# A change to a kernel

A Trainium2 kernel in Tile for eight cores. Each change is traced through the code before it is run; then its result is given, and at the end why.

## The inputs

From the reference program:

~~~python
D_MODEL = 1024
BATCH = 1
SEQ = 1024
DEPTH = 2
MIX_WIDTH = D_MODEL
M_HEADS = 4
M_HEAD_DIM = (MIX_WIDTH // 2) // M_HEADS
M_WIDTH = M_HEADS * M_HEAD_DIM
A_HEADS = 8
A_HEAD_DIM = (MIX_WIDTH - M_WIDTH) // A_HEADS
A_WIDTH = A_HEADS * A_HEAD_DIM
D_FF = 4 * D_MODEL
CONV_WIDTH = 5
M_CHUNK = 64
DILATED_PATTERNS = ((128, 1), (512, 4), (2048, 16))
BAND_BLOCK = 64
ROPE_THETA = 10000.0
NORM_EPS = 1e-6
NEG_INF = -1e30
IN_SPLITS = (M_WIDTH, M_WIDTH, M_WIDTH, M_WIDTH, 2 * M_HEADS, 2 * M_HEADS, A_WIDTH, A_WIDTH, A_WIDTH)
IN_WIDTH = 4 * M_WIDTH + 4 * M_HEADS + 3 * A_WIDTH
kernel_name = "hybrid_mlstm_dilated_attn_encoder"
_drawn_inputs = setup_float32
def setup_float32(seed: int = 0) -> dict:
    key = jax.random.key(0)
    ks = jax.random.split(key, 13)
    f32 = jnp.float32
    nrm = lambda k, shape: jax.random.normal(k, shape, f32)
    x = nrm(ks[0], (BATCH, SEQ, D_MODEL))
    norm1_g = 1.0 + 0.02 * nrm(ks[1], (DEPTH, D_MODEL))
    w_in = nrm(ks[2], (DEPTH, D_MODEL, IN_WIDTH)) * D_MODEL ** -0.5
    conv_w = nrm(ks[3], (DEPTH, CONV_WIDTH, 2 * M_WIDTH)) * CONV_WIDTH ** -0.5
    gate_i_b = 0.1 * nrm(ks[4], (DEPTH, 2 * M_HEADS))
    gate_f_b = (jnp.tile(jnp.linspace(3.0, 6.0, M_HEADS, dtype=f32), 2)[None, :]
                + 0.1 * nrm(ks[5], (DEPTH, 2 * M_HEADS)))
    head_norm_g = 1.0 + 0.02 * nrm(ks[6], (DEPTH, M_WIDTH))
    w_out = nrm(ks[7], (DEPTH, MIX_WIDTH, D_MODEL)) * MIX_WIDTH ** -0.5
    norm2_g = 1.0 + 0.02 * nrm(ks[8], (DEPTH, D_MODEL))
    w_up = nrm(ks[9], (DEPTH, D_MODEL, D_FF)) * D_MODEL ** -0.5
    w_down = nrm(ks[10], (DEPTH, D_FF, D_MODEL)) * D_FF ** -0.5
    final_g = 1.0 + 0.02 * nrm(ks[11], (D_MODEL,))
    return {"x": x, "norm1_g": norm1_g, "w_in": w_in, "conv_w": conv_w,
            "gate_i_b": gate_i_b, "gate_f_b": gate_f_b, "head_norm_g": head_norm_g,
            "w_out": w_out, "norm2_g": norm2_g, "w_up": w_up, "w_down": w_down,
            "final_g": final_g}
def setup_float32(seed=0):
    import zlib
    import numpy as np
    out = dict(_drawn_inputs(seed))
    spreads = {}
    factors = {'norm1_g': 3.377,
     'gate_i_b': 25.262,
     'head_norm_g': 5.574,
     'final_g': 8.077,
     'norm2_g': 3.002}
    for name, (base, spread) in spreads.items():
        noise = np.random.default_rng([zlib.crc32(name.encode()), seed]).standard_normal(out[name].shape)
        drawn = base * np.exp(spread * noise) if base else spread * noise
        out[name] = __import__('jax').numpy.asarray(drawn.astype(out[name].dtype))
    for name, factor in factors.items():
        out[name] = (out[name] * factor).astype(out[name].dtype)
    return out
def setup_inputs():
    return {k: jnp.asarray(v).astype(jnp.bfloat16) for k, v in setup_float32(0).items()}
~~~

## The kernel

This version passes the check below.

~~~python
import math
import numpy as np
import ml_dtypes
import concourse.bass as bass
from concourse import mybir
BF = mybir.dt.float16
WB = mybir.dt.bfloat16
F32 = mybir.dt.float32
AF = mybir.ActivationFunctionType
OP = mybir.AluOpType
AX = mybir.AxisListType
GROUPS = [list(range(8))]
EPS = 1e-6
BIG = 1e30
LNS = -0.5 * math.log(128.0)
NB = 8
def input_shard_spec():
    eight = ("core_a", "core_b", "hbm")
    return {
        "w_up": (None, None, eight),
        "w_down": (None, eight, None),
    }
def _tables():
    bf = ml_dtypes.bfloat16
    t = {}
    eye = np.eye(128, dtype=np.float32)
    rot = np.zeros((128, 128), np.float32)
    for base in (0, 64):
        for d in range(32):
            rot[base + d + 32, base + d] = -1.0
            rot[base + d, base + d + 32] = 1.0
    shift = np.zeros((128, 64), np.float32)
    for d in range(64):
        shift[64 + d, d] = 1.0
    inv = 10000.0 ** (-np.arange(32, dtype=np.float64) / 32)
    ang = inv[:, None] * np.arange(1024)[None, :]
    qscale = np.repeat([-0.125, 1.0], 64)[:, None]
    cos = np.tile(np.cos(ang), (4, 1)) * qscale
    sin = np.tile(np.sin(ang), (4, 1)) * qscale
    t["ibw"] = np.concatenate([eye, np.ones((128, 128), np.float32)], 1).astype(bf)
    perm = np.concatenate([eye[:, r::4] for r in range(4)], 1).T
    t["cbf"] = np.concatenate([eye, rot, shift, cos, sin, perm], 1).astype(np.float16)
    s = np.arange(128)
    triu = (s[:, None] <= s[None, :]).astype(np.float32)
    tril = (s[:, None] >= s[None, :]).astype(np.float32)
    ones = np.ones((128, 128), np.float32)
    mf = np.where(triu > 0, 0.0, -BIG)
    mb = np.where(tril > 0, 0.0, -BIG)
    r = np.repeat(np.arange(4), 32)
    u = np.tile(np.arange(32), 4)
    i = 4 * u + r
    nat = np.concatenate([np.arange(0, 128), np.arange(128, 192), np.arange(-64, 0)])
    win = np.where(np.abs(i[:, None] - nat[None, :]) <= 64, 0.0, BIG)
    win_first = win.copy()
    win_first[:, 192:] = BIG
    win_last = win.copy()
    win_last[:, 128:192] = BIG
    xs = np.arange(480)
    delta = u[:, None] - (xs[None, :] - 224)
    c = (np.abs(delta) <= 64).astype(np.float64) + (delta % 4 == 0)
    cls = np.where(c > 0, -np.log(np.maximum(c, 1.0)), BIG)
    pad = np.zeros((128, 1024), np.float32)
    t["cf32"] = np.concatenate([eye, triu, tril, ones, mf, mb], 1).astype(np.float32)
    t["mask"] = np.concatenate([win_first, win, win_last, cls, pad], 1).astype(np.float32)
    seln = np.zeros((8, 40, 8, 128), np.float32)
    selc = np.zeros((8, 40, 8), np.float32)
    selr = np.zeros((8, 40, 2, 128), np.float32)
    mneg = np.zeros((8, 128, 2), np.float32)
    for p in range(8):
        oh = p & 1
        for d in range(2):
            for k in range(4):
                seln[p, 32 * d + 4 * oh + k, d * 4 + k, :] = -1.0
                selc[p, 32 * d + 4 * oh + k, d * 4 + k] = 1.0
        if oh:
            selr[p, 3, 0, :] = 1.0
            mneg[p, :, 0] = 1.0
        else:
            selr[p, 32 + 4, 1, :] = 1.0
            mneg[p, :, 1] = 1.0
    t["sel"] = np.concatenate([seln.reshape(8, 40, -1), selc, selr.reshape(8, 40, -1)], 2).astype(np.float32)
    t["mneg"] = mneg
    return t
def kernel(tc, ins, outs):
    nc = tc.nc
    V, S, G, T = nc.vector, nc.scalar, nc.gpsimd, nc.tensor
    tabs = _tables()
    dr = {k: nc.inline_tensor(v, name="tab_" + k) for k, v in tabs.items()}
    pid = nc.partition_id()
    head = pid // 2
    oh = pid % 2
    out = outs[0]
    import contextlib
    with contextlib.ExitStack() as ctx:
        cst = ctx.enter_context(tc.sbuf_pool(name="cst", bufs=1))
        wp = ctx.enter_context(tc.sbuf_pool(name="wp", bufs=1))
        ap = ctx.enter_context(tc.sbuf_pool(name="ap", bufs=1))
        sp = ctx.enter_context(tc.sbuf_pool(name="sp", bufs=2))
        pp = ctx.enter_context(tc.psum_pool(name="pp", bufs=8))
        BUFS = {"mm": 2, "sc": 2, "pn": 1}
        ptb = pp.tile([128, 1024], BF, tag="ptb", name="ptb", bufs=1)
        misc = pp.tile([128, 512], F32, tag="misc", name="misc", bufs=1)
        turn = {"pt": 0, "pv": 0, "sm": 0}
        def ps(name="ps", dt=F32, tag="mm"):
            if tag in BUFS:
                n = 1024 if tag == "pn" else 512
                return pp.tile([128, n if dt == F32 else 2 * n], dt, tag=tag, name=name, bufs=BUFS[tag])
            t = turn[tag] = 1 - turn[tag]
            if tag == "pt":
                return ptb[:, 512 * t:512 * t + 512]
            o = 128 * t + (256 if tag == "sm" else 0)
            v = misc[:, o:o + 128]
            return v if dt == F32 else v.bitcast(dt)
        xT = [cst.tile([128, 8, 64], F32, name=f"xT{p}") for p in range(2)]
        xin = ap.tile([128, 1024], WB, tag="qk", name="xin")
        nc.sync.dma_start(out=xin[:], in_=ins["x"][0].rearrange("(h t) f -> h t f", h=2)[:, bass.ds(pid * 64, 64), :])
        ibw = cst.tile([128, 256], WB, name="ibw")
        nc.scalar.dma_start(out=ibw[:], in_=dr["ibw"][:, :])
        rows1 = cst.tile([16, 128], WB, name="rows1")
        nc.scalar.dma_start(out=rows1[:], in_=ins["norm1_g"].rearrange("l (k p) -> (l k) p", p=128))
        epsc = cst.tile([128, 1], F32, name="epsc")
        V.memset(epsc[:], EPS)
        jk0 = cst.tile([128, 1], F32, name="jk0")
        S.activation(jk0[:], epsc[:], AF.Abs_reciprocal_sqrt)
        gb = cst.tile([128, 2, 2, 8], WB, name="gb")
        nc.scalar.dma_start(out=gb[:, :, 0, :], in_=ins["gate_i_b"][:, :].unsqueeze(0).broadcast_to([128, 2, 8]))
        nc.scalar.dma_start(out=gb[:, :, 1, :], in_=ins["gate_f_b"][:, :].unsqueeze(0).broadcast_to([128, 2, 8]))
        rows = cst.tile([46, 128], WB, name="rows")
        cbf = cst.tile([128, 2496], BF, name="cbf")
        IB, ROT, SHF = cbf[:, 0:128], cbf[:, 128:256], cbf[:, 256:320]
        COS, SIN, PERM = cbf[:, 320:1344], cbf[:, 1344:2368], cbf[:, 2368:2496]
        cf = cst.tile([128, 768], F32, name="cf")
        IF, TRIU, TRIL, ONES, MKF, MKB = [cf[:, 128 * j:128 * j + 128] for j in range(6)]
        msk = cst.tile([128, 1984], F32, name="msk")
        sel = cst.tile([40, 1288], F32, name="sel")
        msel = cst.tile([128, 2], F32, name="msel")
        WQ, WK, WO, WA, WV, WG, WOUT, WUP, WDN = [], [], [], [], [], [], [], [], []
        def small_loads():
            cw = ins["conv_w"].rearrange("l t (q h p) -> (l t) q h p", q=2, p=128)
            nc.sync.dma_start(out=rows[0:16, :], in_=ins["norm2_g"].rearrange("l (k p) -> (l k) p", p=128))
            nc.sync.dma_start(out=rows[16:36, :], in_=cw[:, :, bass.ds(head, 1), :].rearrange("x q h p -> x q (h p)"))
            nc.sync.dma_start(out=rows[36:38, :], in_=ins["head_norm_g"].rearrange("l (h p) -> l h p", p=128)[:, bass.ds(head, 1), :].rearrange("l h p -> l (h p)"))
            nc.sync.dma_start(out=rows[38:46, :], in_=ins["final_g"].rearrange("(k p) -> k p", p=128))
        def load_win(l):
            wi = ins["w_in"][l].rearrange("(k p) c -> p k c", p=128)
            wq = wp.tile([128, 8, 128], WB, name=f"wq{l}")
            wk = wp.tile([128, 8, 128], WB, name=f"wk{l}")
            wo = wp.tile([128, 8, 128], WB, name=f"wo{l}")
            wa = wp.tile([128, 8, 128], WB, name=f"wa{l}")
            wv = wp.tile([128, 8, 192], WB, name=f"wv{l}")
            wg = wp.tile([128, 8, 16], WB, name=f"wg{l}")
            d = [nc.sync.dma_start(out=wv[:, :, 0:128], in_=wi[:, :, bass.ds(head * 128 + 1024, 128)]),
                 nc.sync.dma_start(out=wv[:, :, 128:192], in_=wi[:, :, bass.ds(pid * 64 + 3088, 64)]),
                 nc.sync.dma_start(out=wg[:], in_=wi[:, :, 2048:2064]),
                 nc.sync.dma_start(out=wa[:, :, 0:64], in_=wi[:, :, bass.ds(pid * 64 + 2064, 64)]),
                 nc.sync.dma_start(out=wa[:, :, 64:128], in_=wi[:, :, bass.ds(pid * 64 + 2576, 64)])]
            if l == 0:
                small_loads()
            d.append(nc.sync.dma_start(out=wk[:], in_=wi[:, :, bass.ds(head * 128 + 512, 128)]))
            d2 = [nc.sync.dma_start(out=wq[:], in_=wi[:, :, bass.ds(head * 128, 128)]),
                  nc.sync.dma_start(out=wo[:], in_=wi[:, :, bass.ds(head * 128 + 1536, 128)])]
            for lst, w in ((WQ, wq), (WK, wk), (WO, wo), (WA, wa), (WV, wv), (WG, wg)):
                lst.append(w)
            return d, d2
        def load_wout(l):
            wout = wp.tile([128, 8, 1024], WB, tag="wout", name=f"wout{l}")
            WOUT.append(wout)
            return [nc.sync.dma_start(out=wout[:], in_=ins["w_out"][l].rearrange("(k p) c -> p k c", p=128))]
        def load_wmlp(l):
            wup = wp.tile([128, 8, 512], WB, tag="wup", name=f"wup{l}")
            wdn = wp.tile([128, 4, 1024], WB, tag="wdn", name=f"wdn{l}")
            WUP.append(wup)
            WDN.append(wdn)
            return [nc.sync.dma_start(out=wup[:], in_=ins["w_up"][l].rearrange("(k p) c -> p k c", p=128)),
                    nc.sync.dma_start(out=wdn[:], in_=ins["w_down"][l].rearrange("(k p) c -> p k c", p=128))]
        def after(dmas, inst):
            for d in dmas:
                tc.add_manual_dep(d.ins, getattr(inst, "name", None) or inst.ins.name, mybir.DependencyInfo(mybir.DependencyClass.Sync, mybir.DependencyReason.DATA), reason="load order")
        early, late = load_win(0)
        mid = [early.pop(),
               nc.sync.dma_start(out=cbf[:], in_=dr["cbf"][:, :]),
               nc.sync.dma_start(out=cf[:], in_=dr["cf32"][:, :])]
        mid += [nc.sync.dma_start(out=sel[:], in_=dr["sel"][bass.ds(pid, 1), :, :].rearrange("o r c -> (o r) c")),
                nc.sync.dma_start(out=msel[:], in_=dr["mneg"][bass.ds(pid, 1), :, :].rearrange("o r c -> (o r) c"))]
        late += [nc.sync.dma_start(out=msk[:, 0:1248], in_=dr["mask"][:, 0:1248])]
        cols = cst.tile([128, 62], F32, name="cols")
        pr = ps("pr", WB, "sm")
        T.transpose(pr[:, 0:16], rows1[:], ibw[0:16, 0:16])
        V.tensor_copy(cols[:, 0:16], pr[:, 0:16])
        px = ps("px", WB)
        for k in range(8):
            T.transpose(px[:, 128 * k:128 * k + 128], xin[:, 128 * k:128 * k + 128], ibw[:, 0:128])
        for p in range(2):
            (S.copy if p else V.tensor_copy)(xT[p][:], px[:].rearrange("q (k t) -> q k t", k=8)[:, :, 64 * p:64 * p + 64])
        sqt = {}
        def norm_a(p, g, name):
            sq = sp.tile([128, 8, 64], WB, tag="sq", name=name + "sq")
            gx = sp.tile([128, 8, 64], F32, tag="gx", name=name + "gx")
            for h_ in range(2):
                S.activation(sq[:, 4 * h_:4 * h_ + 4, :], xT[p][:, 4 * h_:4 * h_ + 4, :], AF.Square)
            V.tensor_tensor(gx[:], xT[p][:], g.unsqueeze(2).broadcast_to([128, 8, 64]), OP.mult)
            sqt[p] = (sq, gx)
        def norm_b(p, out_ap, name):
            sq, gx = sqt.pop(p)
            pss = ps(name + "ss", tag="sm")
            for k in range(8):
                T.matmul(pss[:, 0:64], lhsT=ibw[:, 128:256], rhs=sq[:, k, :], start=k == 0, stop=k == 7)
            rs = sp.tile([128, 64], F32, tag="rs", name=name + "rs")
            S.activation(rs[:], pss[:, 0:64], AF.Abs_reciprocal_sqrt, bias=epsc[:, 0:1], scale=1.0 / 1024)
            return V.tensor_tensor(out_ap, gx[:], rs[:].unsqueeze(1).broadcast_to([128, 8, 64]), OP.mult)
        hTs = {}
        Ag = ap.tile([128, 2, 8, 16], F32, name="Ag")
        def gate_msg(l):
            pg = ps("pg", tag="sm")
            for p in range(2):
                for k in range(8):
                    T.matmul(pg[0:64, 16 * p:16 * p + 16], lhsT=hTs[p][:, k, :], rhs=WG[l][:, k, :], start=k == 0, stop=k == 7)
            gs = sp.tile([64, 2, 16], F32, tag="gs", name="gs")
            V.tensor_tensor(gs[:], pg[0:64, 0:32].rearrange("q (p g) -> q p g", p=2), gb[0:64, l, :, :].rearrange("q i g -> q (i g)").unsqueeze(1).broadcast_to([64, 2, 16]), OP.add)
            S.activation(gs[:, :, 8:16], gs[:, :, 8:16], AF.Softplus, scale=-1.0)
            with tc.collective(replica_groups=GROUPS, shared_outs=[Ag[:]], sems=1, stream="gates") as cc:
                (r,) = cc.sems
                inc = 0
                for h_ in range(2):
                    for p in range(2):
                        inc += cc.remote_dma_broadcast_einops(Ag[64 * h_:64 * h_ + 64, p], gs[:, p, :], remote_sem=r, repeat="R p f -> S p R f")
                cc.wait_inc(r, inc, acquire=[Ag[:]], expected_ns=10000 if l == 0 else 5000)
        def gather(buf, p, name):
            hT = sp.tile([128, 8, 64], BF, tag="hT", name=name + "hT")
            last = norm_b(p, hT[:], name)
            hTs[p] = hT
            dst = buf[:, :, p, :, :]
            with tc.collective(replica_groups=GROUPS, shared_outs=[dst], sems=1, stream=f"g{p}") as cc:
                (r,) = cc.sems
                inc = cc.remote_dma_broadcast_einops(dst, hT[:], remote_sem=r, repeat="R p k f -> S p k R f")
                sent = nc.cur_bb.bb.instructions[-1]
                cc.wait_inc(r, inc, acquire=[dst], expected_ns=4500)
            return last, sent
        hAb = [ap.tile([128, 8, 2, 8, 64], BF, name="hA"), ap.tile([128, 8, 2, 8, 64], BF, name="h2A")]
        last = None
        for p in range(2):
            norm_a(p, cols[:, 0:8], f"n1_0{p}")
            last, sent = gather(hAb[0], p, f"n1_0{p}")
        gate_msg(0)
        late += load_wout(0) + load_wmlp(0)
        after(mid, last)
        pending = [late]
        pr = ps("pr", WB, "sm")
        T.transpose(pr[:, 0:46], rows[:], ibw[0:46, 0:46])
        V.tensor_copy(cols[:, 16:62], pr[:, 0:46])
        negh = cst.tile([128, 4], F32, name="negh")
        V.memset(negh[:], -0.5)
        lns = cst.tile([128, 1], F32, name="lns")
        V.memset(lns[:], LNS)
        onec = cst.tile([128, 8], F32, name="onec")
        V.memset(onec[:], 1.0)
        nbig = cst.tile([40, 128], F32, name="nbig")
        V.memset(nbig[:], -BIG)
        G64 = cst.tile([128, 2, 32], F32, name="G64")
        V.memset(G64[:], 0.0)
        cm = cst.tile([40, 128], F32, name="cm")
        V.memset(cm[:], 0.0)
        offr = cst.tile([1, 40], F32, name="offr")
        V.memset(offr[:], -BIG)
        ex = cst.tile([128, 2, 8], F32, name="ex")
        V.memset(ex[:], 0.0)
        v_aug = cst.tile([128, 8, 129], BF, name="v_aug")
        V.memset(v_aug[:, :, 128:129], 1.0)
        avx = cst.tile([128, 8, 64], BF, name="avx")
        V.memset(avx[:], 0.0)
        mq_p = cst.tile([128, 516], BF, name="mq_p")
        mk_p = cst.tile([128, 1028], BF, name="mk_p")
        V.memset(mk_p[:, 0:2], 0.0)
        V.memset(mk_p[:, 1026:1028], 0.0)
        halfI = cst.tile([128, 128], BF, name="halfI")
        V.tensor_scalar(halfI[:], ibw[:, 0:128], 0.5, None, OP.mult)
        diag = cst.tile([128, 20, 128], BF, name="diag")
        for l in range(2):
            G.tensor_tensor(diag[:, 10 * l:10 * l + 10], halfI[:].unsqueeze(1).broadcast_to([128, 10, 128]),
                            cols[:, 32 + 10 * l:42 + 10 * l].unsqueeze(2).broadcast_to([128, 10, 128]), OP.mult)
        ov = out[0].rearrange("(h r t) (c f) -> c h t r f", h=2, r=8, c=2)
        oAs, stores = [], []
        def finish_piece(l, p):
            if l == 0:
                last, sent = gather(hAb[0], p, f"n1_1{p}")
                if p == 1:
                    pending.append(load_wmlp(1))
                return sent
            if not oAs:
                oAs.append(ap.tile([128, 2, 8, 512], WB, tag="hA", name="oA"))
            oA = oAs[0]
            yT = sp.tile([128, 8, 64], WB, tag="hT", name="yT")
            norm_b(p, yT[:], f"fin{p}")
            py = ps("py", WB)
            yn = sp.tile([128, 512], WB, tag="t1", name="yn")
            for k in range(8):
                T.transpose(py[64 * (k // 4):64 * (k // 4) + 64, 128 * (k % 4):128 * (k % 4) + 128], yT[:, k, :], ibw[:, 0:128])
            V.tensor_copy(yn[:], py[:, 0:512])
            with tc.collective(replica_groups=GROUPS, shared_outs=[oA[:, p]], sems=1, stream=f"g{p}") as cc:
                (r,) = cc.sems
                inc = cc.remote_dma_broadcast_einops(oA[:, p], yn[:], remote_sem=r, repeat="R p f -> S p R f")
                sent = nc.cur_bb.bb.instructions[-1]
                cc.wait_inc(r, inc, acquire=[oA[:, p]], expected_ns=4500)
            stores.append([nc.sync.dma_start(out=ov[c, p], in_=oA[64 * c:64 * c + 64, p]) for c in range(2)])
            return sent
        def layer(l, between=()):
            hA = hAb[0]
            hflat = hA[:].rearrange("p k h R f -> p k (h R f)")
            cyc = [0]
            def mmps(name):
                cyc[0] += 1
                return ps(name, tag=("mm", "sc")[cyc[0] % 2])
            avn = ap.tile([128, 8, 64], BF, name="avn")
            gl = ap.tile([128, 4, 8], F32, name="gl")
            qk = ap.tile([128, 1024], BF, tag="qk", name="qk")
            kT = ap.tile([64, 1024], BF, name="kT")
            qT = ap.tile([128, 1024], BF, name="qT")
            def nat(R):
                p = mmps("pnat")
                pv = p[:, 0:384].rearrange("p (a c) -> p a c", a=2)
                for a in range(2):
                    for k in range(8):
                        T.matmul(pv[:, a, :], lhsT=hflat[:, k, 128 * (R + a):128 * (R + a) + 128], rhs=WV[l][:, k, :], start=k == 0, stop=k == 7)
                S.copy(v_aug[:, R:R + 2, 0:128], pv[:, :, 0:128])
                V.tensor_copy(avn[:, R:R + 2, :], pv[:, :, 128:192])
            def qk_a(hh):
                sl = slice(512 * hh, 512 * hh + 512)
                p = mmps("pqk")
                for k in range(8):
                    T.matmul(p[:], lhsT=WA[l][:, k, :], rhs=hflat[:, k, sl], start=k == 0, stop=k == 7)
                S.copy(qk[:, sl], p[:])
            def qk_b(hh):
                sl = slice(512 * hh, 512 * hh + 512)
                p = mmps("prot")
                T.matmul(p[:], lhsT=ROT, rhs=qk[:, sl], start=True, stop=True)
                t1 = sp.tile([128, 512], BF, tag="t1", name="t1")
                V.tensor_tensor(t1[:], qk[:, sl], COS[:, sl], OP.mult)
                t2 = sp.tile([128, 512], BF, tag="t2", name="t2")
                V.tensor_tensor(t2[:], p[:], SIN[:, sl], OP.mult)
                V.tensor_tensor(qT[:, sl].rearrange("p (b r u) -> p b r u", b=4, r=4), t1[:].rearrange("p (b u r) -> p b r u", b=4, r=4), t2[:].rearrange("p (b u r) -> p b r u", b=4, r=4), OP.add)
            def qk_c(hh):
                sl = slice(512 * hh, 512 * hh + 512)
                p2 = mmps("pshf")
                T.matmul(p2[0:64, :], lhsT=SHF, rhs=qT[:, sl], start=True, stop=True)
                V.tensor_copy(kT[:, sl].rearrange("p (b u r) -> p b r u", b=4, r=4), p2[0:64, :].rearrange("p (b r u) -> p b r u", b=4, r=4))
            def mkp(hh):
                p = mmps("pmk")
                for k in range(8):
                    T.matmul(p[:], lhsT=WK[l][:, k, :], rhs=hflat[:, k, 512 * hh:512 * hh + 512], start=k == 0, stop=k == 7)
                S.copy(mk_p[:, 2 + 512 * hh:514 + 512 * hh], p[:])
            hooks = list(between) + [None] * 4
            def hook():
                h_ = hooks.pop(0)
                if h_:
                    h_()
            nat(0)
            hook()
            nat(2)
            hook()
            qk_a(0)
            if l == 1:
                gate_msg(1)
            mkp(0)
            if l == 1:
                qk_b(0)
            hook()
            li = gl[:, 0:2, :]
            lf = gl[:, 2:4, :]
            Gown = ap.tile([128, 2, 4], F32, name="Gown")
            Gbs = ap.tile([128, 2, 4], F32, name="Gbs")
            Rc = ap.tile([128, 2], F32, name="Rc")
            woth = ap.tile([128, 4], F32, name="woth")
            em = ap.tile([128, 2, 4], F32, name="em")
            rsm = ap.tile([128, 4], F32, name="rsm")
            ymr = ap.tile([128, 8, 64], BF, name="ymr")
            hold = {}
            mixA = ap.tile([128, 4096], BF, tag="osd0", name="mixA")
            mixB = ap.tile([128, 4096], BF, tag="osd1", name="mixB")
            mixC = ap.tile([128, 4096], BF, tag="orc", name="mixC")
            mixD = ap.tile([128, 1024], F32, tag="uT0", name="mixD")
            argd = ap.tile([128, 2, 4, 128], F32, tag="uT1", name="argd")
            def sub(t_, o_, n_, pat=None, **kw):
                v = t_[:, o_:o_ + n_]
                return v.rearrange(pat, **kw) if pat else v
            Ed = sub(mixA, 0, 1024, "p (d i c) -> p d i c", d=2, i=4)
            Pd = sub(mixA, 1024, 1024, "p (d i c) -> p d i c", d=2, i=4)
            Po = sub(mixA, 2048, 2048, "p (a b) -> p a b", a=4)
            Eo = sub(mixB, 0, 2048, "p (a b) -> p a b", a=4)
            kS = sub(mixB, 2048, 1024)
            qS = sub(mixB, 3072, 512)
            kn = sub(mixB, 3584, 512)
            voth = sub(mixC, 0, 516, "p (a b) -> p a b", a=4)
            vown = sub(mixC, 516, 516, "p (a b) -> p a b", a=4)
            kown = sub(mixC, 1032, 512)
            yms = sub(mixC, 1544, 512)
            Er = sub(mixC, 2056, 512)
            qs = sub(mixC, 2568, 512)
            ym = sub(mixC, 3080, 512, "p (a b) -> p a b", a=4)
            tho = sub(mixD, 0, 512)
            hm = sub(mixD, 512, 512, "p (a b) -> p a b", a=4)
            Tst = ap.tile([128, 2, 129], BF, name="Tst")
            def mqm():
                p = mmps("pmq")
                for k in range(8):
                    T.matmul(p[:], lhsT=WQ[l][:, k, :], rhs=hflat[:, k, bass.ds(oh * 512, 512)], start=k == 0, stop=k == 7)
                S.copy(mq_p[:, 2:514], p[:])
            def mqb():
                pb = ps("pmb", tag="sm")
                for k in range(8):
                    T.matmul(pb[:, 0:4], lhsT=WQ[l][:, k, :], rhs=hflat[:, k, 510:514], start=k == 0, stop=k == 7)
                V.tensor_scalar(mq_p[:, 0:2], pb[:, 0:2], msel[:, 0:1], None, OP.mult)
                V.tensor_scalar(mq_p[:, 514:516], pb[:, 2:4], msel[:, 1:2], None, OP.mult)
            def mop():
                p = ps("pmo")
                for i in range(4):
                    for k in range(8):
                        T.matmul(p[:, 128 * i:128 * i + 128], lhsT=hflat[:, k, bass.ds(oh * 512 + i * 128, 128)], rhs=WO[l][:, k, :], start=k == 0, stop=k == 7)
                S.activation(tho, p[:], AF.Tanh, scale=0.5)
                G.tensor_scalar(tho, tho, 0.5, 0.5, OP.mult, OP.add)
            def conv(src, dbase):
                p = ps("pcv")
                for t in range(5):
                    T.matmul(p[:], lhsT=diag[:, dbase + 2 * t, :], rhs=src(t), start=t == 0, stop=t == 4)
                th = sp.tile([128, 512], F32, tag="th", name="th", bufs=2)
                S.activation(th[:], p[:], AF.Tanh)
                hold["cv"] = (th, p)
            def conv_b(dst):
                th, p = hold["cv"]
                V.scalar_tensor_tensor(dst, th[:], 1.0, p[:], OP.add, OP.mult)
            def convk(hh):
                conv(lambda t: mk_p[:, 512 * hh + t:512 * hh + t + 512], l * 10 + 1)
            def convq():
                conv(lambda t: mq_p[:, t:t + 512], l * 10)
            def decays_d():
                pN = hold["pN"]
                for d in range(2):
                    V.tensor_tensor(argd[:, d], pN[:, d, :].rearrange("p (i c) -> p i c", i=4), argd[:, d], OP.add)
                S.activation(Ed, argd[:], AF.Exp, bias=lns[:, 0:1])
            def decays_o(ii):
                pN = hold["pN"]
                for i in ii:
                    if i < 3:
                        S.activation(Eo[:, i, 128 * (i + 1):512], pN[:, 0, 128 * (i + 1):512], AF.Exp, bias=Gbs[:, 0, i:i + 1])
                    if i > 0:
                        S.activation(Eo[:, i, 0:128 * i], pN[:, 1, 0:128 * i], AF.Exp, bias=Gbs[:, 1, i:i + 1])
            def decays_r():
                S.activation(Er, hold["pN"][:, bass.ds(1 - oh, 1), :].rearrange("p o t -> p (o t)"), AF.Exp, bias=Rc[:, 0:1])
            def state_a():
                G.tensor_copy(vown, v_aug[:, bass.ds(oh * 4, 4), :])
                G.tensor_tensor(voth, v_aug[:, bass.ds(4 - oh * 4, 4), :], woth[:].unsqueeze(2).broadcast_to([128, 4, 129]), OP.mult)
                pkT = hold["pkT"] = ps("pkT", tag="pn")
                pk = pkT[:, 0:512].bitcast(BF)
                for i in range(4):
                    T.transpose(pk[:, 128 * i:128 * i + 128], kS[:, bass.ds(512 - oh * 512 + 128 * i, 128)], IB)
                V.tensor_copy(kn, pk[:, 0:512])
                V.tensor_tensor(qs, qS, Er, OP.mult)
            def state_b():
                pTt = hold["pkT"][:, 512:1024]
                for i in range(4):
                    T.matmul(pTt[:, 0:129], lhsT=kn[:, 128 * i:128 * i + 128], rhs=voth[:, i, :], start=i == 0, stop=i == 3)
                for d in range(2):
                    V.tensor_scalar(Tst[:, d, :], pTt[:, 0:129], msel[:, d:d + 1], None, OP.mult)
            def own():
                V.tensor_copy(kown, kS[:, bass.ds(oh * 512, 512)])
            def intra(i):
                p = ps("pS")
                T.matmul(p[:], lhsT=kown[:, 128 * i:128 * i + 128], rhs=qS, start=True, stop=True)
                V.tensor_tensor(Pd[:, :, i, :], p[:, 128 * i:128 * i + 128].unsqueeze(1).broadcast_to([128, 2, 128]), Ed[:, :, i, :], OP.mult)
                if i < 3:
                    V.tensor_tensor(Po[:, i, 128 * (i + 1):512], p[:, 128 * (i + 1):512], Eo[:, i, 128 * (i + 1):512], OP.mult)
                if i > 0:
                    V.tensor_tensor(Po[:, i, 0:128 * i], p[:, 0:128 * i], Eo[:, i, 0:128 * i], OP.mult)
            ssq = ap.tile([128, 4], F32, name="ssq")
            def numer(c):
                if c == 2:
                    hold["pnum"] = ps("pnum", tag="pn")
                pn_ = hold["pnum"][:, 512 * (c - 2):512 * (c - 1)] if c > 1 else ps("pnum")
                nv = pn_[:, 0:258].rearrange("p (d v) -> p d v", d=2)
                for d in range(2):
                    T.matmul(nv[:, d, :], lhsT=qs[:, 128 * c:128 * c + 128], rhs=Tst[:, d, :], start=True, stop=False)
                    ii = list(range(c + 1) if d == 0 else range(c, 4))
                    for i in ii:
                        lw = Pd[:, d, i, :] if i == c else Po[:, i, 128 * c:128 * c + 128]
                        T.matmul(nv[:, d, :], lhsT=lw, rhs=vown[:, i, :], start=False, stop=i == ii[-1])
                dn = sp.tile([128, 2], F32, tag="dn", name="dn")
                dcol = nv[:, :, 128:129].rearrange("p d o -> p (d o)")
                V.scalar_tensor_tensor(dn[:], dcol, -1.0, em[:, :, c:c + 1].rearrange("p d o -> p (d o)"), OP.mult, OP.max)
                V.tensor_tensor(dn[:], dcol, dn[:], OP.max)
                V.reciprocal(dn[:], dn[:])
                hmf = sp.tile([128, 128], F32, tag="hmf", name="hmf")
                V.tensor_scalar(hmf[:], nv[:, 0, 0:128], dn[:, 0:1], None, OP.mult)
                V.scalar_tensor_tensor(hm[:, c, :], nv[:, 1, 0:128], dn[:, 1:2], hmf[:], OP.mult, OP.add)
                sqs = sp.tile([128, 128], BF, tag="sqs", name="sqs")
                S.activation(sqs[:], hm[:, c, :], AF.Square, accum_out=ssq[:, c:c + 1])
            avc = ap.tile([128, 2, 4, 64], BF, name="avc")
            def vprep():
                G.tensor_copy(avx[0:64, 0:7, :], avn[0:64, 1:8, :])
                G.tensor_copy(avx[64:128, 1:8, :], avn[64:128, 0:7, :])
                p = mmps("pvc")
                for b in range(8):
                    for r in range(4):
                        c0 = ((b // 4) * 4 + r) * 64
                        T.matmul(p[32 * (b % 4):32 * (b % 4) + 32, c0:c0 + 64], lhsT=IB[:, r::4], rhs=avn[:, b, :], start=True, stop=True, tile_position=(0, 32 * (b % 4)))
                V.tensor_copy(avc[:].rearrange("p a r c -> p (a r c)"), p[:])
            def finish_m():
                S.activation(rsm[:], ssq[:], AF.Abs_reciprocal_sqrt, bias=epsc[:, 0:1], scale=1.0 / 128)
                pY = ps("pY", BF)
                for c in range(4):
                    V.scalar_tensor_tensor(ym[:, c, :], hm[:, c, :], rsm[:, c:c + 1], tho[:, 128 * c:128 * c + 128], OP.mult, OP.mult)
                    T.transpose(pY[:, 128 * c:128 * c + 128], ym[:, c, :], IB)
                V.tensor_scalar(yms, pY[:, 0:512], cols[:, 52 + l:53 + l], None, OP.mult)
                with tc.collective(replica_groups=GROUPS, shared_outs=[ymr[:]], sems=1, stream="ym") as cc:
                    (r1,) = cc.sems
                    i1 = cc.remote_dma_broadcast_einops(ymr[:], yms.rearrange("p (s t) -> p s t", s=8), remote_sem=r1, rearrange="R p S f -> S p R f")
                    cc.wait_inc(r1, i1, acquire=[ymr[:]], expected_ns=2500)
            yas = ap.tile([64, 1024], BF, name="yas")
            yv = yas[:].rearrange("q (h s t) -> q h s t", h=2, s=8)
            yar = [ap.tile([128, 9, 64], BF, name=f"yar{p}") for p in range(2)]
            kcls = kT[:].rearrange("p (u r) -> p r u", r=4)
            Pbs, PTs = {}, {}
            def scores(b):
                qb = qT[0:64, 128 * b:128 * b + 128]
                p = ps("psc", tag="sc")
                T.matmul(p[:, 0:128], lhsT=qb, rhs=kT[:, 128 * b:128 * b + 128], start=True, stop=True)
                nx = 128 * (b + 1) if b < 7 else 0
                pv_ = 128 * b - 64 if b > 0 else 0
                T.matmul(p[:, 128:192], lhsT=qb, rhs=kT[:, nx:nx + 64], start=True, stop=True)
                T.matmul(p[:, 192:256], lhsT=qb, rhs=kT[:, pv_:pv_ + 64], start=True, stop=True)
                for r in range(4):
                    T.matmul(p[32 * r:32 * r + 32, 256:512], lhsT=qb[:, 32 * r:32 * r + 32], rhs=kcls[:, r, :], start=True, stop=True, tile_position=(0, 32 * r))
                wb = 0 if b == 0 else (512 if b == 7 else 256)
                cb = 768 + 224 - 32 * b
                st = cb - wb
                mview = msk[:, wb:wb + 2 * st].rearrange("p (a s) -> p a s", a=2)[:, :, 0:256]
                ssb = sp.tile([128, 2, 256], F32, tag="ssb", name="ssb")
                mx = sp.tile([128, 1], F32, tag="mx", name="mx")
                V.tensor_tensor_reduce(out=ssb[:], in0=p[:].rearrange("p (a s) -> p a s", a=2), in1=mview, scale=1.0, scalar=BIG, op0=OP.add, op1=OP.min, accum_out=mx[:])
                Pb = sp.tile([128, 512], BF, tag="Pb", name="Pb", bufs=6)
                ls = sp.tile([128, 1], F32, tag="ls", name="ls", bufs=6)
                S.activation(Pb[:], ssb[:].rearrange("p a s -> p (a s)"), AF.Exp, bias=mx[:, 0:1], scale=-1.0, accum_out=ls[:])
                Pbs[b] = (Pb, ls)
            def scaled(b):
                Pb, ls = Pbs[b]
                rl_ = sp.tile([128, 1], F32, tag="rls", name="rls")
                V.reciprocal(rl_[:], ls[:])
                V.tensor_scalar(Pb[:], Pb[:], rl_[:, 0:1], None, OP.mult)
            def turned(b):
                Pb = Pbs[b][0]
                pt = ptb[:, 512 * (b % 2):512 * (b % 2) + 512]
                for j in range(4):
                    T.transpose(pt[:, 128 * j:128 * j + 128], Pb[:, 128 * j:128 * j + 128], IB)
                PT = sp.tile([128, 512], BF, tag="PT", name="PT")
                V.tensor_copy(PT[:], pt)
                PTs[b] = PT
            def values(b):
                PT = PTs.pop(b)
                o = misc[0:64, 128 * (b % 2):128 * (b % 2) + 128]
                T.matmul(o, lhsT=avn[:, b, :], rhs=PT[:, 0:128], start=True, stop=False, skip_group_check=True)
                T.matmul(o, lhsT=avx[:, b, :], rhs=PT[:, 128:256], start=False, stop=False, skip_group_check=True)
                for a in range(2):
                    for r in range(4):
                        T.matmul(o[:, 32 * r:32 * r + 32], lhsT=avc[:, a, r, :], rhs=PT[:, 256 + 128 * a + 32 * r:256 + 128 * a + 32 * r + 32], start=False, stop=a == 1, skip_group_check=True)
                S.copy(yas[:, 128 * b:128 * b + 128].rearrange("q (u r) -> q r u", r=4), o.rearrange("q (r u) -> q r u", r=4))
            def send_ya(p):
                with tc.collective(replica_groups=GROUPS, shared_outs=[yar[p][:]], sems=1, stream=f"ya{p}") as cc:
                    (r1,) = cc.sems
                    inc = cc.remote_dma_broadcast_einops(yar[p][0:64, 1:9, :], yv[:, p], remote_sem=r1, rearrange="R p S f -> S p R f")
                    inc += cc.remote_dma_broadcast_einops(yar[p][64:128, 0:8, :], yv[:, p], remote_sem=r1, rearrange="R p S f -> S p R f")
                    cc.wait_inc(r1, inc, acquire=[yar[p][:]], expected_ns=2500)
            pout = {}
            def proj_a(p, first):
                for m in range(8):
                    for j in range(4):
                        T.matmul(pout[p][m], lhsT=WOUT[l][:, 4 + j, 128 * m:128 * m + 128], rhs=yar[p][:, 1 + 2 * j, :], start=first and j == 0 and m % 4 == 0, stop=not first and j == 3 and m % 4 == 3, skip_group_check=True)
                    if not first:
                        add(p, m)
            def proj_m(p, first, ms=range(8)):
                for m in ms:
                    for j in range(4):
                        T.matmul(pout[p][m], lhsT=WOUT[l][:, j, 128 * m:128 * m + 128], rhs=ymr[:, 2 * j + p, :], start=first and j == 0 and m % 4 == 0, stop=not first and j == 3 and m % 4 == 3, skip_group_check=True)
                    if not first:
                        add(p, m)
            def add(p, m):
                if m % 4 == 3:
                    h_ = m // 4
                    xf = xT[p][:].rearrange("q k t -> q (k t)")
                    V.tensor_tensor(xf[:, 256 * h_:256 * h_ + 256], xf[:, 256 * h_:256 * h_ + 256], phalf[p][h_], OP.add)
            h2 = hAb[1]
            uTs, osds = {}, {}
            def up(p, fi):
                if fi == 0:
                    uTs[p] = ap.tile([128, 4, 512], WB, tag=f"uT{p}", name="uT")
                pu = mmps("pup")
                for k in range(8):
                    T.matmul(pu[:], lhsT=WUP[l][:, k, 128 * fi:128 * fi + 128], rhs=h2[:, k, p, :, :].rearrange("q r t -> q (r t)"), start=k == 0, stop=k == 7)
                rl = sp.tile([128, 512], WB, tag="rl", name="rl")
                S.activation(rl[:], pu[:], AF.Relu)
                V.tensor_tensor(uTs[p][:, fi, :], rl[:], rl[:], OP.mult)
            def down(p, m):
                if m == 0:
                    osds[p] = ap.tile([128, 8, 8, 64], WB, tag=f"osd{p}", name="osd")
                pd = mmps("pdn")
                for fi in range(4):
                    T.matmul(pd[:], lhsT=WDN[l][:, fi, 128 * m:128 * m + 128], rhs=uTs[p][:, fi, :], start=fi == 0, stop=fi == 3)
                (S.copy if m % 2 else V.tensor_copy)(osds[p][:, :, m, :], pd[:].rearrange("q (s t) -> q s t", s=8))
            def down01(p):
                osds[p] = ap.tile([128, 8, 8, 64], WB, tag=f"osd{p}", name="osd")
                pds = [mmps("pdn"), mmps("pdn")]
                for fis in ((0, 1, 2), (3,)):
                    for m in range(2):
                        for fi in fis:
                            T.matmul(pds[m][:], lhsT=WDN[l][:, fi, 128 * m:128 * m + 128], rhs=uTs[p][:, fi, :], start=fi == 0, stop=fi == 3)
                for m in range(2):
                    (S.copy if m % 2 else V.tensor_copy)(osds[p][:, :, m, :], pds[m][:].rearrange("q (s t) -> q s t", s=8))
            def gate1():
                for h_ in range(2):
                    for p in range(2):
                        src = Ag[64 * h_:64 * h_ + 64, p].rearrange("q (j two) (g h) -> q two g j h", two=2, h=4)[:, h_, :, :, bass.ds(head, 1)]
                        got = V.tensor_copy(gl[64 * h_:64 * h_ + 64, :, 4 * p:4 * p + 4], src.rearrange("q g j o -> q g (j o)"))
                after(pending.pop(), got)
                V.tensor_tensor_scan(ex[:, 0, 1:8], onec[:, 0:7], gl[:, 2, 0:7], 0.0, OP.mult, OP.add)
                V.tensor_tensor_scan(ex[:, 1, 0:7][:, ::-1], onec[:, 0:7], gl[:, 3, 1:8][:, ::-1], 0.0, OP.mult, OP.add)
                pB = ps("pB", tag="sm")
                for d, tri in ((0, TRIU), (1, TRIL)):
                    T.matmul(pB[:, 8 * d:8 * d + 8], lhsT=tri, rhs=gl[:, 2 + d, :], start=True, stop=False)
                    T.matmul(pB[:, 8 * d:8 * d + 8], lhsT=ONES, rhs=ex[:, d, :], start=False, stop=True)
                V.tensor_tensor(G64[:, :, 0:8], li, pB[:, 0:16].rearrange("p (d j) -> p d j", d=2), OP.add)
                V.tensor_copy(Gown[:], G64[:, :, bass.ds(oh * 4, 4)])
                V.tensor_scalar(Gbs[:], Gown[:], LNS, None, OP.add)
                for d, mk in ((0, MKF), (1, MKB)):
                    G.tensor_tensor(argd[:, d], mk.unsqueeze(1).broadcast_to([128, 4, 128]), Gown[:, d, :].unsqueeze(2).broadcast_to([128, 4, 128]), OP.add)
            def gate2():
                pG = ps("pG", tag="sm")
                T.matmul(pG[0:40, 0:128], lhsT=G64[:].rearrange("p a b -> p (a b)")[:, 0:40], rhs=IF, start=True, stop=True)
                V.tensor_tensor_scan(cm[0:8, :], pG[0:8, 0:128], nbig[0:8, :], -BIG, OP.max, OP.max)
                V.tensor_tensor_scan(cm[32:40, ::-1], pG[32:40, 0:128][:, ::-1], nbig[32:40, :], -BIG, OP.max, OP.max)
            def gate3():
                pT = ps("pT", tag="sm")
                T.matmul(pT[0:1, 0:8], lhsT=cm[:, 127:128], rhs=IF[0:40, 0:8], start=True, stop=True)
                T.matmul(pT[0:1, 8:16], lhsT=cm[:, 0:1], rhs=IF[0:40, 32:40], start=True, stop=True)
                V.tensor_tensor_scan(offr[:, 1:8], pT[0:1, 0:7], nbig[0:1, 0:7], -BIG, OP.max, OP.max)
                V.tensor_tensor_scan(offr[:, 32:39][:, ::-1], pT[0:1, 9:16][:, ::-1], nbig[0:1, 0:7], -BIG, OP.max, OP.max)
            def gate4():
                M = hold["M"] = ap.tile([40, 128], F32, name="M")
                pO = ps("pO", tag="sm")
                T.matmul(pO[0:40, 0:1], lhsT=offr[0:1, 0:40], rhs=onec[0:1, 0:1], start=True, stop=True)
                V.tensor_scalar(M[:], cm[:], pO[0:40, 0:1], None, OP.max)
            def gate5():
                M = hold["M"]
                pNt = ps("pN", tag="pn")
                pN = hold["pN"] = pNt[:].rearrange("p (d t) -> p d t", d=2)
                for d in range(2):
                    for i in range(4):
                        j = d * 4 + i
                        T.matmul(pN[:, d, 128 * i:128 * i + 128], lhsT=sel[:, 128 * j:128 * j + 128], rhs=M[:], start=True, stop=True)
            def gate6():
                M = hold["M"]
                pM = ps("pM", tag="sm")
                T.matmul(pM[:, 0:8], lhsT=M[:], rhs=sel[:, 1024:1032], start=True, stop=True)
                T.matmul(pM[:, 8:9], lhsT=sel[:, 1032:1160], rhs=M[:, 127:128], start=True, stop=False)
                T.matmul(pM[:, 8:9], lhsT=sel[:, 1160:1288], rhs=M[:, 0:1], start=False, stop=True)
                V.tensor_copy(Rc[:, 0:1], pM[:, 8:9])
                V.tensor_scalar(Rc[:, 1:2], pM[:, 8:9], -1.0, LNS, OP.mult, OP.add)
                S.activation(woth[:], G64[:].rearrange("p a b -> p (a b)")[:, bass.ds(36 - oh * 36, 4)], AF.Exp, bias=Rc[:, 1:2])
                V.tensor_tensor(em[:], Gown[:], li[:, :, bass.ds(oh * 4, 4)], OP.subtract)
                V.tensor_tensor(em[:], em[:], pM[:, 0:8].rearrange("p (d j) -> p d j", d=2), OP.subtract)
                V.tensor_scalar(em[:], em[:], 80.0, None, OP.min)
                S.activation(em[:], em[:], AF.Exp)
            front = tc.manual_schedule(engines={mybir.EngineType.PE})
            front.__enter__()
            qk_a(1)
            if l == 0:
                mkp(1)
                qk_b(0)
                nat(4)
                gate1()
                qk_c(0)
                qk_b(1)
                gate2()
                nat(6)
                qk_c(1)
                gate3()
            else:
                qk_c(0)
                gate1()
                mkp(1)
                qk_b(1)
                gate2()
                nat(4)
                qk_c(1)
                gate3()
                nat(6)
            front.__exit__(None, None, None)
            region = tc.manual_schedule(engines={mybir.EngineType.PE, mybir.EngineType.DVE, mybir.EngineType.Activation})
            region.__enter__()
            mqm()
            gate4()
            convk(0)
            scores(0)
            conv_b(kS[:, 0:512])
            mqb()
            gate5()
            scaled(0)
            convk(1)
            scores(1)
            conv_b(kS[:, 512:1024])
            gate6()
            scaled(1)
            convq()
            decays_r()
            decays_o((0,))
            vprep()
            conv_b(qS)
            decays_d()
            own()
            turned(0)
            scores(2)
            state_a()
            intra(0)
            decays_o((1, 2, 3))
            values(0)
            turned(1)
            scaled(2)
            intra(1)
            mop()
            values(1)
            scores(3)
            state_b()
            intra(2)
            turned(2)
            scaled(3)
            intra(3)
            scores(4)
            values(2)
            turned(3)
            numer(0)
            scaled(4)
            scores(5)
            values(3)
            send_ya(0)
            numer(1)
            turned(4)
            scaled(5)
            scores(6)
            numer(2)
            values(4)
            scaled(6)
            scores(7)
            numer(3)
            junk = sp.tile([128, 1], F32, tag="junk", name="junk")
            S.activation(junk[:], Pbs[7][1][:], AF.Abs_reciprocal_sqrt)
            scaled(7)
            turned(5)
            p0 = [ps("pout0", tag="sc"), ps("pout0", tag="sc")]
            p1 = ps("pout1", tag="pn")
            pout[0] = [t[:, 64 * i:64 * i + 64] for t in p0 for i in range(4)]
            pout[1] = [p1[:, 512 * h_ + 64 * i:512 * h_ + 64 * i + 64] for h_ in range(2) for i in range(4)]
            phalf = {0: [t[:, 0:256] for t in p0], 1: [p1[:, 0:256], p1[:, 512:768]]}
            proj_a(0, True)
            finish_m()
            values(5)
            turned(6)
            turned(7)
            values(6)
            values(7)
            send_ya(1)
            n2 = cols[:, 16 + 8 * l:24 + 8 * l]
            proj_m(0, False)
            norm_a(0, n2, f"n2_{l}0")
            proj_m(1, True)
            gather(hAb[1], 0, f"n2_{l}0")
            proj_a(1, False)
            norm_a(1, n2, f"n2_{l}1")
            last, _ = gather(hAb[1], 1, f"n2_{l}1")
            up(0, 0)
            up(0, 1)
            if l == 0:
                w1, w2 = load_win(1)
                after(w1 + w2 + load_wout(1), last)
            for fi in range(2, 4):
                up(0, fi)
            down01(0)
            for m in range(2, 8):
                down(0, m)
            rx = ap.tile([128, 8, 64], WB, name="rx")
            with tc.collective(replica_groups=GROUPS, shared_outs=[rx[:]], shared_ins=[osds[0][:]], sems=1, stream="r0") as cc:
                (r1,) = cc.sems
                i1 = cc.remote_dma_broadcast_einops(rx[:].rearrange("q k t -> q (k t)"), osds[0][:].rearrange("q s k t -> q s (k t)"), remote_sem=r1, reduce="R p S f -> S p f", op=OP.add)
                cc.wait_inc(r1, i1, acquire=[rx[:]], acquire_for_writing=[osds[0][:]], expected_ns=8000)
            for fi in range(4):
                up(1, fi)
            xf = [xT[p][:].rearrange("q k t -> q (k t)") for p in range(2)]
            gnext, nn = (cols[:, 8:16], "n1_1") if l == 0 else (cols[:, 54:62], "fin")
            V.tensor_tensor(xf[0], xf[0], rx[:].rearrange("q k t -> q (k t)"), OP.add)
            norm_a(0, gnext, nn + "0")
            down01(1)
            down(1, 2)
            sent = finish_piece(l, 0)
            orc = ap.tile([128, 2, 8, 256], WB, name="orc")
            with tc.collective(replica_groups=GROUPS, shared_outs=[orc[:]], sems=2, stream="r1") as cc:
                with tc.issue_after(sent):
                    for h_ in range(2):
                        for m in range(max(3, 4 * h_), 4 * h_ + 4):
                            down(1, m)
                        i1 = cc.remote_dma_broadcast_einops(orc[:, h_], osds[1][:, :, 4 * h_:4 * h_ + 4, :].rearrange("q s k t -> q s (k t)"), remote_sem=cc.sems[h_], rearrange="R p S f -> S p R f")
                        cc.wait_inc(cc.sems[h_], i1, acquire=[orc[:, h_]], expected_ns=3500)
            def fold(h_):
                pz = mmps("psum")
                for R in range(8):
                    T.matmul(pz[:, 0:256], lhsT=ibw[:, 0:128], rhs=orc[:, h_, R, :], start=R == 0, stop=R == 7)
                got = V.tensor_tensor(xf[1][:, 256 * h_:256 * h_ + 256], xf[1][:, 256 * h_:256 * h_ + 256], pz[:, 0:256], OP.add)
                if h_ == 1 and stores:
                    after(stores[0], got)
            def hook_a():
                fold(1)
                norm_a(1, gnext, nn + "1")
            def hook_b():
                finish_piece(l, 1)
            fold(0)
            if l == 0:
                return [hook_a, hook_b, lambda: region.__exit__(None, None, None)]
            hook_a()
            hook_b()
            region.__exit__(None, None, None)
        hooks = layer(0)
        layer(1, hooks)
~~~

## The check

Each version is built for the chip and then run in the instruction-level simulator with its race detector on. The run must end, and the outputs must be finite and agree with the reference within bounds. A version can fail by a data race, a semaphore race, a deadlock, NaN or inf, wrong values, a read of memory that it has not written, or a refusal by the build. The simulator fills memory that was never written with NaN and refuses most reads of bytes that still belong to an earlier tile. Tile gives a tile its slot at its first write; tiles of one tag take their slots in the order in which the code first writes them, while other ready work may be reordered; a deadlock over slots is found when the kernel is built.

## Change 1, to the kernel above

~~~diff
--- before.py
+++ after.py
@@ -448,14 +448,13 @@
             def state_a():
                 G.tensor_copy(vown, v_aug[:, bass.ds(oh * 4, 4), :])
                 G.tensor_tensor(voth, v_aug[:, bass.ds(4 - oh * 4, 4), :], woth[:].unsqueeze(2).broadcast_to([128, 4, 129]), OP.mult)
-                pkT = hold["pkT"] = ps("pkT", tag="pn")
-                pk = pkT[:, 0:512].bitcast(BF)
+                pk = ps("pk", BF)
                 for i in range(4):
                     T.transpose(pk[:, 128 * i:128 * i + 128], kS[:, bass.ds(512 - oh * 512 + 128 * i, 128)], IB)
                 V.tensor_copy(kn, pk[:, 0:512])
                 V.tensor_tensor(qs, qS, Er, OP.mult)
             def state_b():
-                pTt = hold["pkT"][:, 512:1024]
+                pTt = ps("pTt")
                 for i in range(4):
                     T.matmul(pTt[:, 0:129], lhsT=kn[:, 128 * i:128 * i + 128], rhs=voth[:, i, :], start=i == 0, stop=i == 3)
                 for d in range(2):
@@ -543,14 +542,14 @@
                 Pb, ls = Pbs[b]
                 rl_ = sp.tile([128, 1], F32, tag="rls", name="rls")
                 V.reciprocal(rl_[:], ls[:])
-                V.tensor_scalar(Pb[:], Pb[:], rl_[:, 0:1], None, OP.mult)
+                G.tensor_scalar(Pb[:], Pb[:], rl_[:, 0:1], None, OP.mult)
             def turned(b):
                 Pb = Pbs[b][0]
                 pt = ptb[:, 512 * (b % 2):512 * (b % 2) + 512]
                 for j in range(4):
                     T.transpose(pt[:, 128 * j:128 * j + 128], Pb[:, 128 * j:128 * j + 128], IB)
                 PT = sp.tile([128, 512], BF, tag="PT", name="PT")
-                V.tensor_copy(PT[:], pt)
+                S.copy(PT[:], pt)
                 PTs[b] = PT
             def values(b):
                 PT = PTs.pop(b)
@@ -705,10 +704,9 @@
             scores(1)
             conv_b(kS[:, 512:1024])
             gate6()
+            convq()
             scaled(1)
-            convq()
             decays_r()
-            decays_o((0,))
             vprep()
             conv_b(qS)
             decays_d()
@@ -717,17 +715,18 @@
             scores(2)
             state_a()
             intra(0)
-            decays_o((1, 2, 3))
+            decays_o((0, 1))
             values(0)
             turned(1)
+            intra(1)
             scaled(2)
-            intra(1)
-            mop()
-            values(1)
+            decays_o((2, 3))
             scores(3)
             state_b()
+            values(1)
             intra(2)
             turned(2)
+            mop()
             scaled(3)
             intra(3)
             scores(4)
~~~

### Trace

1. The hunks in the diff's order.
   - `state_a` stops taking the two-bank `pn` tile for `pkT`. It takes `pk = ps("pk", BF)`, tag `mm`, one bank.
   - `state_b` takes `pTt = ps("pTt")`, tag `mm`, in place of the upper half of `pkT`.
   - `scaled` moves the scaling of `Pb` from V to G. `turned` moves the copy `PT <- pt` from V to S.
   - The schedule puts `convq()` before `scaled(1)` and drops `decays_o((0,))` from before `vprep()`.
   - After `intra(0)`, `decays_o((1, 2, 3))` becomes `decays_o((0, 1))`. `intra(1)` moves above `scaled(2)`, and `decays_o((2, 3))` enters before `scores(3)`.
   - `values(1)` moves after `state_b()`, and `mop()` moves after `turned(2)`.

2. PSUM space. `ptb` is 1024 fp16, which is 2 KiB or one bank. `misc` is one bank, `mm` two, `sc` two, and `pn` is 1024 fp32, or two banks. The total is 8 banks before and after, since no tag or `bufs` changes. `ps("pk", BF)` gives [128, 1024] fp16, 2048 bytes, so `pk[:, 0:512]` is within one bank. The space holds.

3. Can the `pn` and `mm` tags lock up? `pn` is now first written by `pN` (`gate5`), then `pnum` (`numer(2)`), then `pout1`. The readers of `pN` are `decays_r`, `decays_d`, `decays_o((0, 1))` and, last, `decays_o((2, 3))`, all issued well before `numer(2)`. Earlier `pkT` needed `pN` released before `state_a`, which is why all of `decays_o` could not sit later. That constraint on `pkT` is gone. In `mm`, the order is `pcv` (`convq`), `pvc` (`vprep`), `pk`, `pS` for 0, `pS` for 1, `pTt`, `pS` for 2, `pmo`, `pS` for 3. Each one's readers are issued within its own function, except that `pcv` is read by `conv_b(qS)`, which precedes `state_a`. `vprep` uses `mmps`, which alternates `mm` and `sc`. At most one older `mm` tile is held there, so a slot is free. No cycle shows.

4. `hold["pkT"]` is removed as a name. It was set in `state_a` and read only in `state_b`, both rewritten. The `kn` that `state_b` multiplies is still written by `V.tensor_copy(kn, pk[:, 0:512])`. `pTt[:, 0:129]` is written with `start=i == 0`, and only those columns are read.

5. Is `G.tensor_scalar(Pb[:], Pb[:], rl_[:, 0:1], ...)` legal? `Pb` is fp16 in SBUF and `rl_` is fp32 in SBUF. The Trainium skill's PSUM page bars GpSimd only from PSUM, and no PSUM operand is here. `Pb` is in place, and the reader `turned(b)` on the tensor engine is ordered by a semaphore that Tile generates. `Pb` has `bufs=6`, and `rls` has two slots with its reader on G; Tile makes the third writer wait. G is not in the region's manual engines, and none of its inputs depends on later work. This closes.

6. Is `S.copy(PT[:], pt)` legal? The scalar engine reads PSUM at any dtype and writes SBUF. `pt` shares the `ptb` bank between both halves. `turned(1)` writes the upper half while the copy of the lower half could run, a pairing that on one bank and quadrant collides; Tile serialises a same-bank pair of two engines within one tensor, so the change from V to S keeps that order.

7. `convq()` before `scaled(1)`: `convq` stores `hold["cv"]`. `conv_b(kS[:, 512:1024])` has consumed the previous entry before that, and `conv_b(qS)` takes the new one. `scaled(1)` does not touch `hold`. `values(1)` after `state_b()` still precedes `turned(3)`, whose `PT` is the second one after it, and `values(1)` pops `PTs[1]`. `turned(2)` follows `values(1)`. `mop()` writes `tho`, read first in `finish_m`, still much later.

8. The moved `decays_o`. Which call writes `Eo[:, 0, ...]`, and who reads it first? The writer is `S.activation(Eo[:, i, 128 * (i + 1):512], ...)` for `i < 3`. With `i = 0` it writes `Eo[:, 0, 128:512]`, 384 columns.
   The reader is in `intra(i)`: `V.tensor_tensor(Po[:, i, 128 * (i + 1):512], p[:, 128 * (i + 1):512], Eo[:, i, 128 * (i + 1):512], OP.mult)`. For `i = 0` it reads exactly `Eo[:, 0, 128:512]`.
   The old order was `decays_o((0,))`, `vprep()`, ..., `intra(0)`. The new order is `state_a()`, `intra(0)`, `decays_o((0, 1))`. The read is now traced before the write.

9. The other trips. `intra(1)` reads `Eo[:, 1, 256:512]` and `Eo[:, 1, 0:128]`, written by `decays_o((0, 1))` above it. `intra(2)` reads row 2 and `intra(3)` reads `Eo[:, 3, 0:384]`; both come from `decays_o((2, 3))` above them. Only trip 0 is out of order.

10. Might dependency tracking put the write first anyway? Tile derives dependencies from the order of the trace: a read followed by a write of the same bytes is a write-after-read, so the activation waits for the multiply. DVE is also in the manual schedule, so `intra(0)` keeps its place on that queue. The multiply always runs first.

11. What do the bytes hold in layer 0? `Eo = sub(mixB, 0, 2048, ...)` is columns 0 to 2047 of `mixB`, the first tile of tag `osd1`. Its slot is taken when `conv_b(kS[:, 0:512])` writes columns 2048 to 2559. By `intra(0)` the writers of `mixB` have reached only `kS` (2048:3072), `qS` (3072:3584) and `kn` (3584:4096). Columns 128 to 511, which are `Eo[:, 0, 128:512]`, have no writer yet; `osds[1]` of the same tag comes only at `down01(1)`. In layer 1 that slot would hold the old `osd` bytes.

12. Does the bad value matter? `Po[:, 0, 128:512]` becomes `lw` in `numer(1)`, `numer(2)` and `numer(3)` for `d = 0`, `i = 0`, and feeds `hm`, `ym` and the broadcast. The NaN fill would reach the outputs if the run went on.

13. Weighing. The PSUM retagging and the engine swaps close. The certain fault, on every schedule and first in layer 0, is the read of `Eo[:, 0, 128:512]` by `intra(0)` before any instruction has written it. It is ordered, so no race is expected; NaN would be its consequence. The forecast is a failure as a read of never-written memory, with NaN the nearest other way of showing itself.

Verdict before the run: it reads memory that it has not written, or goes out of bounds (chance of passing: 3 in 100).

### Result

The version read memory that it had not written, or went out of bounds.

~~~text
concourse.bass_interp.WorkerFailure: Worker process crashed during simulation: 1 (exit code 1), 2 (exit code 1), 3 (exit code 1), 4 (exit code 1), 5 (exit code 1), 6 (exit code 1), 7 (exit code 1), 8 (exit code 1)
Worker 1 raised RuntimeError: Attempt to read data for sbuf tensor mixB_358 (id: 69) accessed memory that's uninitialized
(The other workers' errors are in this exception's `raised`, and on stderr.)
~~~

## Why change 1 failed

Another version passed the same check. Against the failing version:

~~~diff
--- before.py
+++ after.py
@@ -713,9 +713,9 @@
             own()
             turned(0)
             scores(2)
+            decays_o((0, 1))
             state_a()
             intra(0)
-            decays_o((0, 1))
             values(0)
             turned(1)
             intra(1)
~~~

`intra(0)` runs `V.tensor_tensor(Po[:, i, 128 * (i + 1):512], p[:, 128 * (i + 1):512], Eo[:, i, 128 * (i + 1):512], OP.mult)` with i = 0, so it reads `Eo[:, 0, 128:512]`. The only writer of those 384 columns is `decays_o` with 0 in its tuple. The change dropped `decays_o((0,))` from before `vprep()` and put `decays_o((0, 1))` after `intra(0)`.

The rule comes from the code and from how Tile tracks accesses: a read traced before the write is ordered as write-after-read, so the activation waits for the multiply. `Eo` is `sub(mixB, 0, 2048, ...)`. In layer 0 the slot has so far received only `kS`, `qS` and `kn`, columns 2048 to 4095, so columns 128 to 511 are unwritten. The message names `mixB_358` and no instruction; of the two calls that the repair moves `decays_o((0, 1))` past, `state_a()` and `intra(0)`, only `intra(0)` reads `Eo`, and with that one move the version passes.

The repair moves `decays_o((0, 1))` above `state_a()`, ahead of `intra(0)`. The write then precedes the read, a cure and not a silenced check.

A chip would be harmed: the multiply would use whatever bytes the slot held, and `Po[:, 0, 128:512]` feeds `numer(1)`, `numer(2)` and `numer(3)`. Not run on a chip.

The trace in hindsight. The forecast was right. Step 8 decided it by setting writer against reader, and steps 10 and 11 fixed the order and the unwritten columns.

Step 7 is false in "read first in `finish_m`": `mop` itself reads `tho` in `G.tensor_scalar(tho, tho, 0.5, 0.5, OP.mult, OP.add)`, and `finish_m` is the first reader outside `mop`. Its conclusion stands.

Step 3's "all of `decays_o` could not sit later" is false: the kernel before the change had `decays_o((1, 2, 3))` after `state_a()`, reading `pN` after `pkT` was traced; the true old state is one `pn` tile of two banks with `bufs` 1.

The result settles step 12's doubt: the refused read came before NaN.

To carry over. When a reordering splits or moves a call that fills rows of a shared scratch tile, match each row's writer against the first call that reads it, row 0 included; Tile keeps the traced order and will not move the write ahead of the read.
